# A change to a kernel

A Trainium2 kernel in Tile. Each change is traced through the code before it is run; then its result is given, and at the end why.

## The reference

~~~python
import math
import jax, jax.numpy as jnp
from jax import lax
import numpy as np
D_MODEL = 1024
BATCH = 1
SEQ = 1024
DEPTH = 2
N_A_LAYERS = DEPTH // 2
N_B_LAYERS = DEPTH - N_A_LAYERS
GLA_HEADS = 4
GLA_DK = D_MODEL // 2
GLA_DV = D_MODEL
GLA_HK = GLA_DK // GLA_HEADS
GLA_HV = GLA_DV // GLA_HEADS
GLA_GATE_RANK = 16
GLA_GATE_NORM = 16.0
GLA_CHUNK = 64
DIFF_HEADS = 8
DIFF_HD = D_MODEL // (2 * DIFF_HEADS)
DIFF_VD = 2 * DIFF_HD
DIFF_QK = DIFF_HEADS * 2 * DIFF_HD
DIFF_V = DIFF_HEADS * DIFF_VD
Q_BLOCK = 128
ROPE_THETA = 10000.0
D_FF = 2816
CONV_WIDTH = 3
EPS = 1e-6
kernel_name = 'yoco_gla_diffattn_convffn'
def rmsnorm(x, w):
    xf = x.astype(jnp.float32)
    y = xf * lax.rsqrt(jnp.mean(xf * xf, axis=-1, keepdims=True) + EPS)
    return (y * w.astype(jnp.float32)).astype(x.dtype)
def rope_tables(seq):
    pos = jnp.arange(seq, dtype=jnp.float32)
    inv = ROPE_THETA ** (-jnp.arange(0, DIFF_HD, 2, dtype=jnp.float32) / DIFF_HD)
    f = pos[:, None] * inv[None, :]
    emb = jnp.concatenate([f, f], axis=-1)
    return jnp.cos(emb), jnp.sin(emb)
def apply_rope(x, cos, sin):
    c = cos[None, :, None, None, :]
    s = sin[None, :, None, None, :]
    x1, x2 = jnp.split(x, 2, axis=-1)
    rot = jnp.concatenate([-x2, x1], axis=-1)
    return (x.astype(jnp.float32) * c + rot.astype(jnp.float32) * s).astype(x.dtype)
def gla_mix(h, w_qkvg, w_gk1, w_gk2, b_gk, onorm_w, w_o):
    B, S, _ = h.shape
    C = GLA_CHUNK
    N = S // C
    proj = h @ w_qkvg
    q, k, v, g = jnp.split(proj, [GLA_DK, 2 * GLA_DK, 2 * GLA_DK + GLA_DV], axis=-1)
    gk = jax.nn.log_sigmoid(((h @ w_gk1) @ w_gk2 + b_gk).astype(jnp.float32)) / GLA_GATE_NORM
    def heads_k(t):
        return t.astype(jnp.float32).reshape(B, N, C, GLA_HEADS, GLA_HK).transpose(0, 3, 1, 2, 4)
    q = heads_k(q) * (GLA_HK ** -0.5)
    k = heads_k(k)
    gk = heads_k(gk)
    v = v.astype(jnp.float32).reshape(B, N, C, GLA_HEADS, GLA_HV).transpose(0, 3, 1, 2, 4)
    b = jnp.cumsum(gk, axis=3)
    b_last = b[:, :, :, -1:, :]
    q_in = q * jnp.exp(b)
    k_in = k * jnp.exp(-b)
    k_end = k * jnp.exp(b_last - b)
    causal = jnp.tril(jnp.ones((C, C), dtype=bool))
    scores = jnp.einsum('bhncd,bhnjd->bhncj', q_in, k_in)
    scores = jnp.where(causal, scores, 0.0)
    o_intra = jnp.einsum('bhncj,bhnje->bhnce', scores, v)
    contrib = jnp.einsum('bhncd,bhnce->bhnde', k_end, v)
    decay = jnp.exp(b_last[:, :, :, 0, :])
    def step(state, inp):
        d, c = inp
        return d[..., None] * state + c, state
    init = jnp.zeros((B, GLA_HEADS, GLA_HK, GLA_HV), jnp.float32)
    _, s_prev = lax.scan(step, init, (jnp.moveaxis(decay, 2, 0), jnp.moveaxis(contrib, 2, 0)))
    s_prev = jnp.moveaxis(s_prev, 0, 2)
    o_inter = jnp.einsum('bhncd,bhnde->bhnce', q_in, s_prev)
    o = (o_intra + o_inter).transpose(0, 2, 3, 1, 4).reshape(B, S, GLA_HEADS, GLA_HV)
    o = rmsnorm(o.astype(h.dtype), onorm_w).reshape(B, S, GLA_DV)
    o = o * jax.nn.silu(g)
    return o @ w_o
def shared_kv(h, kv_norm_w, w_kv, cos, sin):
    B, S, _ = h.shape
    kv = rmsnorm(h, kv_norm_w) @ w_kv
    k, v = jnp.split(kv, [DIFF_QK], axis=-1)
    k = apply_rope(k.reshape(B, S, DIFF_HEADS, 2, DIFF_HD), cos, sin)
    v = v.reshape(B, S, DIFF_HEADS, DIFF_VD)
    return k, v
def diff_attn(h, k_sh, v_sh, w_q, lam_p, subln_w, w_o, lam_init, cos, sin):
    B, S, _ = h.shape
    q = apply_rope((h @ w_q).reshape(B, S, DIFF_HEADS, 2, DIFF_HD), cos, sin)
    lp = lam_p.astype(jnp.float32)
    lam = jnp.exp(jnp.sum(lp[0] * lp[1])) - jnp.exp(jnp.sum(lp[2] * lp[3])) + lam_init
    nqb = S // Q_BLOCK
    qb = jnp.moveaxis(q.reshape(B, nqb, Q_BLOCK, DIFF_HEADS, 2, DIFF_HD), 1, 0)
    kpos = jnp.arange(S)
    scale = DIFF_HD ** -0.5
    def block(args):
        qblk, i = args
        s = jnp.einsum('bqhcd,bkhcd->bhcqk', qblk, k_sh).astype(jnp.float32) * scale
        qpos = i * Q_BLOCK + jnp.arange(Q_BLOCK)
        mask = kpos[None, :] <= qpos[:, None]
        s = jnp.where(mask[None, None, None], s, -jnp.inf)
        p = jax.nn.softmax(s, axis=-1)
        a = p[:, :, 0] - lam * p[:, :, 1]
        return jnp.einsum('bhqk,bkhe->bqhe', a.astype(v_sh.dtype), v_sh)
    o = lax.map(block, (qb, jnp.arange(nqb)))
    o = jnp.moveaxis(o, 0, 1).reshape(B, S, DIFF_HEADS, DIFF_VD)
    o = rmsnorm(o, subln_w) * (1.0 - lam_init)
    return o.reshape(B, S, DIFF_V) @ w_o
def conv_ffn(h, w_in, conv_w, conv_b, w_out):
    S = h.shape[1]
    u = h @ w_in
    up = jnp.pad(u, ((0, 0), (CONV_WIDTH - 1, 0), (0, 0)))
    c = sum(up[:, j:j + S, :] * conv_w[j] for j in range(CONV_WIDTH)) + conv_b
    a, g = jnp.split(c, 2, axis=-1)
    return (jax.nn.silu(g) * a) @ w_out
def setup_inputs(seed: int = 0) -> dict:
    key = jax.random.key(seed)
    ks = jax.random.split(key, 24)
    def nrm(k, shape, scale):
        return jax.random.normal(k, shape, jnp.float32) * scale
    def gain(k, shape):
        return 1.0 + 0.02 * jax.random.normal(k, shape, jnp.float32)
    D = D_MODEL
    return {
        'x': nrm(ks[0], (BATCH, SEQ, D), 1.0),
        'attn_norm_w': gain(ks[1], (DEPTH, D)),
        'ffn_norm_w': gain(ks[2], (DEPTH, D)),
        'gla_w_qkvg': nrm(ks[3], (N_A_LAYERS, D, 2 * GLA_DK + 2 * GLA_DV), D ** -0.5),
        'gla_w_gk1': nrm(ks[4], (N_A_LAYERS, D, GLA_GATE_RANK), D ** -0.5),
        'gla_w_gk2': nrm(ks[5], (N_A_LAYERS, GLA_GATE_RANK, GLA_DK), GLA_GATE_RANK ** -0.5),
        'gla_b_gk': nrm(ks[6], (N_A_LAYERS, GLA_DK), 0.1),
        'gla_onorm_w': gain(ks[7], (N_A_LAYERS, GLA_HV)),
        'gla_w_o': nrm(ks[8], (N_A_LAYERS, GLA_DV, D), GLA_DV ** -0.5),
        'kv_norm_w': gain(ks[9], (D,)),
        'w_kv': nrm(ks[10], (D, DIFF_QK + DIFF_V), D ** -0.5),
        'diff_w_q': nrm(ks[11], (N_B_LAYERS, D, DIFF_QK), D ** -0.5),
        'diff_lambda': nrm(ks[12], (N_B_LAYERS, 4, DIFF_HD), 0.1),
        'diff_subln_w': gain(ks[13], (N_B_LAYERS, DIFF_VD)),
        'diff_w_o': nrm(ks[14], (N_B_LAYERS, DIFF_V, D), DIFF_V ** -0.5),
        'ffn_w_in': nrm(ks[15], (DEPTH, D, 2 * D_FF), D ** -0.5),
        'ffn_conv_w': nrm(ks[16], (DEPTH, CONV_WIDTH, 2 * D_FF), CONV_WIDTH ** -0.5),
        'ffn_conv_b': nrm(ks[17], (DEPTH, 2 * D_FF), 0.02),
        'ffn_w_out': nrm(ks[18], (DEPTH, D_FF, D), D_FF ** -0.5),
        'final_norm_w': gain(ks[19], (D,)),
    }
def reference(x, attn_norm_w, ffn_norm_w, gla_w_qkvg, gla_w_gk1, gla_w_gk2, gla_b_gk, gla_onorm_w, gla_w_o,
              kv_norm_w, w_kv, diff_w_q, diff_lambda, diff_subln_w, diff_w_o,
              ffn_w_in, ffn_conv_w, ffn_conv_b, ffn_w_out, final_norm_w):
    S = x.shape[1]
    cos, sin = rope_tables(S)
    h = x
    k_sh = None
    v_sh = None
    for l in range(DEPTH):
        if l == N_A_LAYERS:
            k_sh, v_sh = shared_kv(h, kv_norm_w, w_kv, cos, sin)
        a_in = rmsnorm(h, attn_norm_w[l])
        if l < N_A_LAYERS:
            h = h + gla_mix(a_in, gla_w_qkvg[l], gla_w_gk1[l], gla_w_gk2[l], gla_b_gk[l], gla_onorm_w[l], gla_w_o[l])
        else:
            j = l - N_A_LAYERS
            lam_init = 0.8 - 0.6 * math.exp(-0.3 * l)
            h = h + diff_attn(a_in, k_sh, v_sh, diff_w_q[j], diff_lambda[j], diff_subln_w[j], diff_w_o[j], lam_init, cos, sin)
        h = h + conv_ffn(rmsnorm(h, ffn_norm_w[l]), ffn_w_in[l], ffn_conv_w[l], ffn_conv_b[l], ffn_w_out[l])
    return rmsnorm(h, final_norm_w)
_drawn_inputs = setup_inputs
def setup_inputs(seed=0):
    import zlib
    import numpy as np
    out = dict(_drawn_inputs(seed))
    spreads = {}
    factors = {'ffn_norm_w': 2.716,
     'gla_onorm_w': 3.798,
     'kv_norm_w': 3.954,
     'diff_subln_w': 5.78,
     'final_norm_w': 2.83}
    for name, (base, spread) in spreads.items():
        noise = np.random.default_rng([zlib.crc32(name.encode()), seed]).standard_normal(out[name].shape)
        drawn = base * np.exp(spread * noise) if base else spread * noise
        out[name] = __import__('jax').numpy.asarray(drawn.astype(out[name].dtype))
    for name, factor in factors.items():
        out[name] = (out[name] * factor).astype(out[name].dtype)
    return out
~~~

## The kernel

This version passes the check below. Parts that the changes do not touch are left out, as marked.

~~~python
import math
from collections import deque
from contextlib import ExitStack
import concourse.bass as bass
import concourse.tile as tile
from concourse import mybir
from concourse._compat import with_exitstack
F32 = mybir.dt.float32
F32R = mybir.dt.float32r
BF16 = mybir.dt.bfloat16
AF = mybir.ActivationFunctionType
ALU = mybir.AluOpType
AX = mybir.AxisListType
P = 128
S = 1024
D = 1024
ND = D // P
NB = S // P
HALF = 512
EPS = 1e-6
GH, GK, GV, GR = 4, 128, 256, 16
AH, HD, VD = 8, 64, 128
DFF = 2816
NF = DFF // P
NSLOT = 44
T256 = 7
WIN = 4
LASTF = 3
VGP = 4
OGP = 4
LAM_INIT = 0.8 - 0.6 * math.exp(-0.3 * 1)
NEG = -3.0e38
# ... lines 33 to 59 left out
):
    nc = tc.nc
    PE, ACT, DVE, POOL = nc.tensor, nc.scalar, nc.vector, nc.gpsimd
    const = ctx.enter_context(tc.tile_pool(name="const", bufs=1))
    up = ctx.enter_context(tc.tile_pool(name="up", bufs=NSLOT))
    sm = ctx.enter_context(tc.tile_pool(name="sm", bufs=3))
    pp = ctx.enter_context(tc.tile_pool(name="pp", bufs=8, space=bass.MemoryType.PSUM))
    dram = ctx.enter_context(tc.tile_pool(name="dram", bufs=1, space=bass.MemoryType.DRAM))
    count = [0]
    def uid(s):
        count[0] += 1
        return f"{s}_{count[0]}"
    def U(name, dt=F32):
        return up.tile([P, 1026], dt, tag="u", name=uid(name))[:, 0:1024]
    def rawtile(name):
        return up.tile([P, 1024], F32, tag="raw", name=uid(name), bufs=4)
    def PS(name):
        return pp.tile([P, 512], F32, tag="p", name=uid(name))
    def H(hf):
        return slice(hf * HALF, (hf + 1) * HALF)
    def tt(eng, o, a, b, op):
        eng.tensor_tensor(out=o, in0=a, in1=b, op=op)
    def stt(eng, o, a, s, b, op0, op1):
        eng.scalar_tensor_tensor(out=o, in0=a, scalar=s, in1=b, op0=op0, op1=op1)
    def lo_of(eng, lo, x, hi, scale=1.0):
        stt(eng, lo, x, scale, hi.bitcast(F32), ALU.mult, ALU.subtract)
    ctx.enter_context(tc.manual_schedule(engines={PE.engine, ACT.engine, nc.sync.engine}))
    ACT.preload_act_table_set("natural_log_exp_and_others")
    gains_sb = const.tile([P, 6, ND], F32, name="gains_sb")
    nc.sync.dma_start(gains_sb, gains.rearrange("p (g d) -> p g d", g=6))
    ones = const.tile([P, P], F32, name="ones")
    POOL.memset(ones, 1.0)
    nhalf = const.tile([P, NB], F32, name="nhalf")
    POOL.memset(nhalf, -0.5)
    def gain(g, d):
        return gains_sb[:, g, d:d + 1]
# ... lines 96 to 103 left out
    def plan_ffn(l):
        for i in range(NF):
            plan.append((w_in[l, i], w_in[l, NF + i], "pair"))
    plan_ffn(0)
    def plan_v(c):
        for j in range(4):
            plan.append((w_v[c * 4 + j], (G_KV, 2 * j, 2)))
# ... lines 111 to 120 left out
    LOADS, AHEAD, WENG = 3, 2, DVE
    def emit_load():
        src, *g = plan[nxt[0]]
        nxt[0] += 1
        raw = rawtile("raw")
        nc.sync.dma_start(raw, src)
        if g[-1] == "pair":
            raw = raw, rawtile("raw")
            nc.sync.dma_start(raw[1], g[0])
        loaded.append((raw, g[-1]))
# ... lines 131 to 156 left out
    def halves(x, name, eng=None):
        t = U(name, F32R)
        ACT.activation(t[:, H(0)], x, AF.Copy)
        if eng is POOL:
            tt(POOL, t[:, H(1)], x, t[:, H(0)].bitcast(F32), ALU.subtract)
        else:
            lo_of(DVE, t[:, H(1)], x, t[:, H(0)])
        return t
# ... lines 165 to 183 left out
    def emit_piece():
        ready.append(next(pair[0]))
    def prefetch(n, eng=None):
        while len(ready) < n and (pair or loaded or nxt[0] < len(plan)):
            emit_split(eng)
        while nxt[0] < len(plan) and (not loaded if plan[nxt[0]][-1] == "pair" else
                                      len(loaded) + len(ready) < max(n, LOADS)):
            emit_load()
    def take():
        prefetch(1)
        r = ready.popleft()
        prefetch(AHEAD)
        return r
    def proj_half(w, X, hf, ps=None, ks=range(ND)):
        wh, wl = (t.rearrange("p (k n) -> p k n", k=ND) for t in w)
        o = PS("pf") if ps is None else ps
        for k in ks:
            xh, xl = X[k]
            PE.matmul(o, wh[:, k], xh[:, H(hf)], start=(k == 0), stop=False)
            PE.matmul(o, wl[:, k], xh[:, H(hf)], start=False, stop=False)
            PE.matmul(o, wh[:, k], xl[:, H(hf)], start=False, stop=(k == ND - 1))
        return o
    def proj_F(w, X):
        return [proj_half(w, X, hf) for hf in range(2)]
    def rsqrt_small(y, ssq_ps, n, width, eps=None):
        m = sm.tile([P, NB], F32, tag="rs_m", name=uid("rs_m"))[:, 0:width]
        t = sm.tile([P, NB], F32, tag="rs_t", name=uid("rs_t"))[:, 0:width]
        y0 = sm.tile([P, NB], F32, tag="rs_y", name=uid("rs_y"))[:, 0:width]
# ... lines 212 to 220 left out
    def bcast_rows(col8, hf):
        ps = PS("rb")
        for b in range(4):
            c = col8[:, 4 * hf + b:4 * hf + b + 1]
            PE.matmul(ps[:, b * P:(b + 1) * P], c.broadcast_to([P, P]), ident, start=True, stop=True)
        return ps
    def split(x, scale=1.0, eng=DVE):
        xh = U("xh", F32R)
        xl = U("xl", F32R)
        ACT.activation(xh, x, AF.Copy, scale=scale)
        if eng is POOL:
            tt(POOL, xl, x, xh.bitcast(F32), ALU.subtract)
        else:
            lo_of(DVE, xl, x, xh, scale)
        return xh, xl
    class Norm:
        pool_adds = ND - 1
        def __init__(self, g=None, want_split=True):
            self.X, self.n, self.g, self.want = [], 0, g, want_split
        def add(self, x):
            d = self.n
            self.n += 1
            if self.want:
                self.X.append(split(x, scale=1.0 if self.g is None else gain(self.g, d)))
            if d == 0:
                self.acc = U("ssq")
                ACT.activation(self.acc, x, AF.Square)
            else:
                sq = U("sq")
                ACT.activation(sq, x, AF.Square)
                tt(POOL if d < self.pool_adds else DVE, self.acc, self.acc, sq, ALU.add)
        def finish1(self):
            st = PS("st")
            for b in range(NB):
                PE.matmul(st[:, b:b + 1], self.acc[:, b * P:(b + 1) * P], ones[:, 0:1], start=True, stop=True)
            self.rtok = sm.tile([P, NB], F32, tag="rtok", name=uid("rtok"), bufs=2)
            rsqrt_small(self.rtok, st[:, 0:NB], D, NB)
        def finish2(self):
            self.rbc = U("rbc")
            for hf in range(2):
                DVE.tensor_copy(self.rbc[:, H(hf)], bcast_rows(self.rtok, hf))
    class Wide(Norm):
        pool_adds = ND // 2
        def __init__(self, g, hs):
            super().__init__(g, False)
            self.hs, self.xs, self.f = hs, [], {q: [] for q in ("11", "21", "22", "t1", "t2", "t3", "t4")}
# ... lines 267 to 290 left out
    class Late:
        def __init__(self, g=None):
            self.g, self.X, self.begun = g, [None] * ND, set()
            self.acc = U("ssq")
            self.rtok = sm.tile([P, NB], F32, tag="rtok", name=uid("rtok"), bufs=2)
            self.rbc = U("rbc")
# ... lines 297 to 313 left out
        def finish1(self, hf):
            st = PS("st")
            for b in range(4):
                c = hf * HALF + b * P
                PE.matmul(st[:, b:b + 1], self.acc[:, c:c + P], ones[:, 0:1], start=True, stop=True)
            rsqrt_small(self.rtok[:, 4 * hf:4 * hf + 4], st[:, 0:4], D, 4)
        def finish2(self, hf):
            DVE.tensor_copy(self.rbc[:, H(hf)], bcast_rows(self.rtok, hf))
            if self.g is None:
                return
            for d in range(ND):
                o = self.X[d][:, H(hf)]
                tt(POOL if d % 3 == 2 else DVE, o, o, self.rbc[:, H(hf)], ALU.mult)
                nc.sync.dma_start(out[d][:, H(hf)], o)
    hs = [[dram.tile([P, S], F32, name=f"hs{l}_{d}") for d in range(ND)] for l in range(2)]
    td = [[dram.tile([P, 7, 2, HALF], F32, name=f"td{l}_{j}") for j in range((NF // 2 + 1) // 2)] for l in range(2)]
# ... lines 330 to 336 left out
    X = nm.X
    tps = proj_F(take(), X)
    ident = const.tile([P, P], F32, name="ident")
# ... lines 340 to 345 left out
    bgk_sb = const.tile([P, GH], F32, name="bgk_sb")
# ... lines 347 to 351 left out
    def blocks(t):
        return t.rearrange("p (b t) -> p b t", t=P)
    class Decay:
        def __init__(self, hd):
            self.hd = hd
        def gate(self):
            bias = bgk_sb[:, self.hd:self.hd + 1]
            ab = U("ab")
            self.mn = U("mn")
            for hf in range(2):
                gp = PS("gp")
                PE.matmul(gp, g2h[:, self.hd * P:(self.hd + 1) * P], T[:, H(hf)], start=True, stop=True)
                ACT.activation(ab[:, H(hf)], gp, AF.Abs, bias=bias)
                DVE.tensor_scalar(out=self.mn[:, H(hf)], in0=gp, scalar1=bias, scalar2=0.0, op0=ALU.add, op1=ALU.min)
            ACT.activation(ab, ab, AF.Exp, scale=-1.0)
            ACT.activation(ab, ab, AF.Ln, bias=1.0)
            tt(POOL, self.mn, self.mn, ab, ALU.subtract)
        def scan(self):
            b = self.b = U("b")
            for n in range(NB):
                tk = slice(n * P, (n + 1) * P)
                DVE.tensor_tensor_scan(out=b[:, tk], data0=ones, data1=self.mn[:, tk], initial=0.0,
                                       op0=ALU.mult, op1=ALU.add)
            self.dm = U("dm")
            tt(POOL, blocks(self.dm), blocks(b), blocks(b)[:, :, 63:64].broadcast_to([P, NB, P]), ALU.subtract)
        def exps(self):
            self.ep = U("ep")
            ACT.activation(self.ep, self.dm, AF.Exp, scale=inv)
            ACT.activation(self.dm, self.dm, AF.Exp, scale=-inv)
            ACT.activation(self.b, self.b, AF.Exp, scale=inv)
            self.dec = sm.tile([P, NB], F32, tag="dec", name=uid("dec"), bufs=2)
            DVE.tensor_copy(self.dec, blocks(self.b)[:, :, P - 1])
    class Head:
        def __init__(self, hd):
            self.hd = hd
            self.V = [U("v"), U("v")]
            self.W = [U("wg"), U("wg")]
            self.og, self.a, self.ssq = {}, {}, {}
            self.st = None
        def q(self, hf):
            if hf == 0:
                self.w = take()
                self.qps = []
            self.qps.append(proj_half(self.w, X, hf))
        def q_out(self):
            self.qr = U("qr")
            for hf in range(2):
                tt(DVE, self.qr[:, H(hf)], self.qps[hf], nm.rbc[:, H(hf)], ALU.mult)
        def k(self, hf):
            if hf == 0:
                self.w = take()
                self.kps = []
            else:
                prefetch(VGP)
            self.kps.append(proj_half(self.w, X, hf))
        def k_out(self):
            self.km = U("kr")
            for hf in range(2):
                tt(DVE, self.km[:, H(hf)], self.kps[hf], nm.rbc[:, H(hf)], ALU.mult)
            del self.kps, self.qps, self.w
        def decayed(self, dk):
            self.dec = dk.dec
            tt(DVE, self.km, self.km, dk.dm, ALU.mult)
            self.qm = U("qm")
            stt(DVE, self.qm, self.qr, qscale, dk.ep, ALU.mult, ALU.mult)
            self.ke = U("ke")
            tt(POOL, blocks(self.ke), blocks(self.km), blocks(dk.ep)[:, :, P - 1:P].broadcast_to([P, NB, P]), ALU.mult)
            stt(DVE, self.qr, self.qr, qscale, dk.b, ALU.mult, ALU.mult)
            self.qi = self.qr
        def vg(self, n):
# ... lines 422 to 439 left out
            sg = sm.tile([P, GV], F32, tag="t256", name=uid("sg"), bufs=T256)
# ... lines 441 to 445 left out
        def scores(self, n):
# ... lines 447 to 451 left out
            sc = sm.tile([P, P], F32, tag="t128", name=uid("sc"), bufs=5)
# ... lines 453 to 456 left out
            if n < NB - 1:
                ket = sm.tile([P, P], F32, tag="t128", name=uid("ket"), bufs=5)
                DVE.tensor_copy(ket, wk[:, P:2 * P])
            self.a[n] = sc, ket, wk
        def outputs(self, n):
# ... lines 462 to 473 left out
            if n < NB - 1:
                s = sm.tile([P, GV], F32, tag="t256", name=uid("state"), bufs=T256)
                if n == 0:
                    DVE.tensor_copy(s, wk[:, 2 * P:4 * P])
                else:
                    stt(DVE, s, self.st, self.dec[:, n:n + 1], wk[:, 2 * P:4 * P], ALU.mult, ALU.add)
                self.st = s
            if i == 0:
                self.ssq[j] = sm.tile([P, NB], F32, tag="ossq", name=uid("ossq"), bufs=2)
            junk = sm.tile([P, GV], F32, tag="t256", name=uid("junk"), bufs=T256)
            ACT.activation(junk, o, AF.Square, accum_out=self.ssq[j][:, i:i + 1])
            w = self.W[j][:, i * GV:(i + 1) * GV]
            tt(DVE, w, o, w, ALU.mult)
        def norm(self, j):
            ro = sm.tile([P, NB], F32, tag="ro", name=uid("ro"), bufs=2)
            rsqrt_small(ro[:, 0:4], self.ssq[j][:, 0:4], GV, 4)
            for i in range(4):
                w = self.W[j][:, i * GV:(i + 1) * GV]
                ACT.activation(w, w, AF.Copy, scale=ro[:, i:i + 1])
        def turn(self, j):
            og = self.og[j] = U("og")
            for e in range(2):
                tp = PS("tp")
                for i in range(4):
                    PE.transpose(tp[:, i * P:(i + 1) * P], self.W[j][:, i * GV + e * P:i * GV + (e + 1) * P], ident)
                DVE.tensor_copy(og[:, H(e)], tp)
    od = [dram.tile([P, 2, S], F32, name=f"od{i}") for i in range(GH - 1)]
    def spill(hd, head, j):
        if hd < GH - 1:
            nc.sync.dma_start(od[hd][:, :, H(j)], head.og.pop(j).rearrange("p (e t) -> p e t", e=2))
    decs = [Decay(hd) for hd in range(GH)]
    hds = [None] * GH
    def begin(hd):
        hds[hd] = Head(hd)
    side = {}
    def after(hd, u, f, *a):
        side.setdefault(12 * hd + u, []).append((f, a))
    def gate_rank():
        tf = U("tf")
        for hf in range(2):
            tt(DVE, tf[:, H(hf)], tps[hf], nm.rbc[:, H(hf)], ALU.mult)
        ACT.activation(T, tf, AF.Copy)
        lo_of(DVE, T[32:64], tf[32:64], T[32:64])
    T = U("T", F32R)
    after(0, 1, nm.finish1)
    after(0, 3, nm.finish2)
    after(0, 3, gate_rank)
    for f, u in ((lambda: hds[0].q_out(), 3), (lambda: hds[0].k_out(), 3), (decs[0].gate, 4), (decs[0].scan, 5),
                 (decs[0].exps, 6), (lambda: hds[0].decayed(decs[0]), 6)):
        after(0, u, f)
    for hd in range(GH):
        lag = 3 if hd == 0 else 0
        def call(name, *a, hd=hd):
            getattr(hds[hd], name)(*a)
        if hd > 0:
            after(hd, 1, call, "q_out")
            after(hd, 3, call, "k_out")
            after(hd, 3, lambda hd=hd: hds[hd].decayed(decs[hd]))
        for n in range(NB):
            after(hd, 5 + n + lag, call, "scores", n)
            after(hd, 6 + n + lag, call, "outputs", n)
        for j in range(2):
            after(hd, 9 + 4 * j + lag, call, "norm", j)
            after(hd, 11 + 4 * j + lag, call, "turn", j)
            after(hd, 11 + 4 * j + lag, lambda hd=hd, j=j: spill(hd, hds[hd], j))
        if hd < GH - 1:
            after(hd, 9, decs[hd + 1].gate)
            after(hd, 10, decs[hd + 1].scan)
            after(hd, 11, decs[hd + 1].exps)
    O = []
    def og_load(k):
        t = rawtile("ogr")
        nc.sync.dma_start(t, od[k // 2][:, k % 2])
        O.append(split(t))
    for k in range(OGP):
        after(GH - 1, 12 - OGP + k, og_load, k)
    def run_side(u):
        for f, a in side.pop(u, ()):
            f(*a)
    for hd in range(GH):
        begin(hd)
        for u in range(12):
            if u < 2:
                hds[hd].q(u)
            elif u < 4:
                hds[hd].k(u - 2)
            else:
                hds[hd].vg(u - 4)
            run_side(12 * hd + u)
    del X
    nf = Wide(G_FFN0, hs[0])
    wos = [take() for _ in range(2)]
    pss = [[PS("wo"), PS("wo")] for _ in range(2)]
    for k in range(ND - 2):
        for d in range(2):
            for hf in range(2):
                proj_half(wos[d], O, hf, pss[d][hf], [k])
        run_side(12 * GH + k)
        if k + OGP < ND - 2:
            og_load(k + OGP)
    prev = hds[GH - 1]
    for e in range(2):
        oh, ol = U("oh", F32R), U("ol", F32R)
        for j in range(2):
            src = prev.og[j][:, H(e)]
            ACT.activation(oh[:, H(j)], src, AF.Copy)
            lo_of(DVE, ol[:, H(j)], src, oh[:, H(j)])
        O.append((oh, ol))
    for d in range(ND):
        t = U("h")
        nc.sync.dma_start(t, xT[d])
        if d >= 2:
            wos.append(take())
            pss.append([None, None])
        for hf in range(2):
            ps = proj_half(wos[d], O, hf, pss[d][hf], range(ND - 2 if d < 2 else 0, ND))
            tt(DVE, t[:, H(hf)], ps, t[:, H(hf)], ALU.add)
        wos[d] = None
        nf.add(t)
    del O, wos, pss, t
    cv = const.tile([P, 2, 2 * NF, 4], F32, name="cv")
    nc.sync.dma_start(cv, conv.rearrange("p (l f c) -> p l f c", l=2, c=4))
    def ffn(l, nm, g):
        nonlocal AHEAD
        nonlocal LOADS
        F = nm.f
        FS = ("11", "t2", "21", "t3", "t1", "t4", "22")
        up_tiles = {}
        def mid(i, n, o):
            ua, ug = up_tiles[i]
            a1, a2, g1, g2 = (t[:, 2 + q * HALF:2 + (q + 1) * HALF] for t in (ua, ug) for q in range(2))
            if n == 0:
                ACT.activation(a1, o, AF.Copy)
            elif n == 1:
                tt(DVE, a2, o, a1, ALU.add)
                if i == 0:
                    POOL.tensor_copy(a1, g2)
            elif n == 2:
                tt(DVE, g2 if i == 0 else a1, o, a1, ALU.add)
            elif n == 3:
                tt(DVE, g1, o, a2, ALU.add)
            elif n == 4:
                tt(DVE, g2, o, g1, ALU.add)
                tt(DVE, a2, o, a2, ALU.add)
            elif n == 5:
                tt(DVE, g1, o, g1, ALU.add)
                tt(POOL, ug[:, 2:2 + S], ug[:, 2:2 + S], nm.rbc, ALU.mult)
            else:
                tt(DVE, a2, o, a2, ALU.add)
                tt(POOL, ua[:, 2:2 + S], ua[:, 2:2 + S], nm.rbc, ALU.mult)
        def product(i, n):
            if n == 0:
                ut = [up.tile([P, 1026], F32, tag="u", name=uid("u")) for _ in range(2)]
                for t in ut:
                    POOL.memset(t[:, 0:2], 0.0)
                up_tiles[i] = ut
            w = take()
            o = PS("pf")
            fs = F[FS[n]]
            for k in range(ND // 2):
                wh, wl = w[:, k * P:(k + 1) * P], w[:, HALF + k * P:HALF + (k + 1) * P]
                xh, xl = fs[k][:, H(0)], fs[k][:, H(1)]
                PE.matmul(o, wh, xh, start=(k == 0), stop=False)
                PE.matmul(o, wl, xh, start=False, stop=False)
                PE.matmul(o, wh, xl, start=False, stop=(k == ND // 2 - 1))
            return o
        def conv_0(f, ut):
            c = U("c")
            ACT.activation(c, ut[:, 2:2 + S], AF.Identity, scale=cv[:, l, f, 2:3], bias=cv[:, l, f, 3:4])
            return c
        def conv_1(f, ut, c):
            stt(DVE, c, ut[:, 1:1 + S], cv[:, l, f, 1:2], c, ALU.mult, ALU.add)
            stt(DVE, c, ut[:, 0:S], cv[:, l, f, 0:1], c, ALU.mult, ALU.add)
        ca, cg = {}, {}
        def conv_a(i):
            ca[i] = conv_0(i, up_tiles[i][0])
            conv_1(i, up_tiles[i][0], ca[i])
            up_tiles[i][0] = None
        def conv_g0(i):
            cg[i] = conv_0(NF + i, up_tiles[i][1])
            conv_1(NF + i, up_tiles.pop(i)[1], cg[i])
        def conv_g1(i):
            gt = cg.pop(i)
            ACT.activation(gt, gt, AF.Silu)
            a = ca.pop(i)
            tt(DVE, a, a, gt, ALU.mult)
            ca["m" if i % 2 == 0 else "a"] = a
            if i % 2 == 1:
                mix(i)
        spills = []
        def spill_m():
            for dst, src in spills:
                nc.sync.dma_start(dst, src.rearrange("p (n t) -> p n t", n=2) if len(dst.shape) == 3 else src)
            spills.clear()
        def mix(i):
            m, a = ca.pop("m"), ca.pop("a")
            b11, b12, b21, b22 = m[:, H(0)], m[:, H(1)], a[:, H(0)], a[:, H(1)]
            q, e = divmod(i // 2, 2)
            dst = td[l][q][:, :, e]
            t, u = U("mt"), U("mt")
            tt(POOL, t[:, H(0)], b12, b11, ALU.subtract)
            tt(POOL, t[:, H(1)], b22, t[:, H(0)], ALU.subtract)
            tt(POOL, b12, b22, b12, ALU.subtract)
            tt(POOL, u[:, H(0)], b21, t[:, H(1)], ALU.subtract)
            spills.extend([(dst[:, 2:4], a), (dst[:, 0:2], m), (dst[:, 4:6], t), (dst[:, 6], u[:, H(0)])])
        NJ = NF // 2
        CG = (0, 1, 2, 4, 6)
        SRC = (0, 1, 5, 4, 3, 6, 2)
        E, O, lp, rp, rraw, acc, ht = {}, {}, {}, {}, {}, {}, []
        t1, t2 = {}, {}
        def load_w(f):
            t = (O if f % 2 else E)[f // 2] = U("wo")
            nc.sync.dma_start(t, w_out[l, f])
        def load_r(n, j):
            if n < 7:
                r = rraw[n, j] = rawtile("tr")
                k = min(2, NJ - j)
                nc.sync.dma_start(r[:, 0:k * HALF].rearrange("p (e t) -> p e t", e=k), td[l][j // 2][:, SRC[n], 0:k])
        def factors(n, j):
            a, b = ((w[j][:, H(0)], w[j][:, H(1)]) if j in w else (None, None) for w in (E, O))
            if n == 0:
                x = a[0]
            elif n == 1:
                x = U("ws")[:, H(0)]
                tt(POOL, x, a[0], a[1], ALU.subtract)
            elif n == 2:
                x = a[0]
                tt(POOL, a[1], a[1], b[1], ALU.add)
                tt(DVE, x, a[1], x, ALU.subtract)
            elif n == 3:
                x = a[1]
            elif n == 4:
                x = a[0]
                tt(POOL, x, b[0], x, ALU.subtract)
                del E[j]
            elif n == 5:
                x = b[1]
            else:
                x = b[0]
                del O[j]
            lp[n, j] = halves(x, "lp")
            rp[n, j] = halves(rraw[n, j - j % 2][:, H(j % 2)], "rp")
            if j % 2 == 1 or j == NJ - 1:
                del rraw[n, j - j % 2]
        def unit(n, j, d):
            if (n, d) not in acc:
                acc[n, d] = PS("out")
            o, w, x = acc[n, d], lp[n, j], rp[n, j]
            wh, wl = w[:, d * P:(d + 1) * P], w[:, HALF + d * P:HALF + (d + 1) * P]
            PE.matmul(o, wh, x[:, H(0)], start=(j == 0), stop=False)
            PE.matmul(o, wl, x[:, H(0)], start=False, stop=False)
            PE.matmul(o, wh, x[:, H(1)], start=False, stop=(j == NJ - 1))
        def gather(n, d):
            o = acc.pop((n, d))
            if n < 2:
                t = (t1, t2)[n]
                if d % 2 == 0:
                    t[d // 2] = U("pt")
                ACT.activation(t[d // 2][:, H(d % 2)], o, AF.Copy)
                return
            h11, h12, h21, h22 = (ht[k][:, H(q)] for k in (d, d + 4) for q in range(2))
            if n == 2:
                p1, p7 = t1[d // 2][:, H(d % 2)], t2[d // 2][:, H(d % 2)]
                tt(POOL, h11, h11, p1, ALU.add)
                tt(DVE, p1, o, p1, ALU.add)
                tt(DVE, p7, p1, p7, ALU.add)
                tt(POOL, h12, h12, p1, ALU.add)
                tt(POOL, h21, h21, p7, ALU.add)
                tt(DVE, h22, h22, p7, ALU.add)
                if d % 2 == 1:
                    del t1[d // 2], t2[d // 2]
            elif n == 3:
                tt(DVE, h12, o, h12, ALU.add)
                tt(DVE, h22, o, h22, ALU.add)
            elif n == 4:
                tt(DVE, h12, o, h12, ALU.add)
            elif n == 5:
                tt(DVE, h21, o, h21, ALU.add)
            else:
                tt(DVE, h11, o, h11, ALU.add)
                sink.add(d, 0, ht[d])
        AHEAD = WIN
        for i in range(NF):
            for p, n in enumerate(range(7) if i else (0, 2, 1, 3, 4, 5, 6)):
                if i == NF - 1:
                    AHEAD, LOADS = min(WIN, 6 - p), 0
                    if p > 0:
                        load_w(2 * p - 2)
                    if p in (3, 5):
                        load_r(0, p - 3)
                    if p > 4:
                        factors(0, p - 5)
                mid(i, n, product(i, n))
                if i == NF - 1:
                    del F[FS[n]]
                if i == 0 and n == 1:
                    nm.finish1()
                if i == 0 and n == 4:
                    nm.finish2()
                if i > 0 and n == 2:
                    conv_a(i - 1)
                if i > 0 and n == 3:
                    conv_g0(i - 1)
                    if i < NF - 1:
                        conv_g1(i - 1)
                if n == 4:
                    spill_m()
        steps = [(n, j) for n in range(7) for j in range(NJ)]
        for g_, (n, j) in enumerate(steps):
            if g_ == CG[0]:
                conv_g1(NF - 2)
            if g_ == CG[1]:
                conv_a(NF - 1)
            if g_ == CG[2]:
                conv_g0(NF - 1)
            if g_ == CG[3]:
                conv_g1(NF - 1)
            if g_ == CG[4]:
                spill_m()
            if 0 <= g_ + 6 < NJ:
                load_w(2 * (g_ + 6))
            if 8 <= g_ < 8 + NJ:
                load_w(2 * (g_ - 8) + 1)
            if 19 <= g_ < 19 + ND:
                t = U("h")
                nc.sync.dma_start(t, hs[l][g_ - 19])
                ht.append(t)
            if g_ + 4 < len(steps) and steps[g_ + 4][1] % 2 == 0:
                load_r(*steps[g_ + 4])
            if g_ + 2 < len(steps):
                factors(*steps[g_ + 2])
            if n == 4 and j == NJ - 1:
                sink = Late(g)
            if n == 6:
                AHEAD, LOADS = 2, 3
                if j > 5:
                    prefetch(min(4, j - 5))
                if j >= NJ - LASTF:
                    continue
            for d in range(4):
                unit(n, j, d)
            del lp[n, j], rp[n, j]
            if j == NJ - 1:
                for d in range(4):
                    gather(n, d)
            if n == 5 and j < ND:
                sink.add(j, 1, ht[j])
            if n == 5 and j == ND:
                sink.finish1(1)
            if n == 5 and j == ND + 2:
                sink.finish2(1)
            if n == 6 and j < 4:
                sink.add(j + 4, 0, ht[j + 4])
        for d in range(4):
            for j in range(NJ - LASTF, NJ):
                unit(6, j, d)
            gather(6, d)
        lp.clear()
        rp.clear()
        return sink
    nkv = ffn(0, nf, None)
    first[0] = True
    AHEAD = 2
    lp = U("lp")[:, 0:4 * HD].rearrange("p (a d) -> p a d", a=4)
    nc.sync.dma_start(lp, lam_p.rearrange("p (a d) -> p a d", a=4))
    sub_sb = const.tile([P, 1], F32, name="sub_sb")
    nc.sync.dma_start(sub_sb, subln)
    maskb = const.tile([P, P], BF16, name="maskb")
    identb = const.tile([P, P], BF16, name="identb")
    DVE.tensor_copy(identb, ident)
    mraw = U("mraw")[:, 0:P]
    nc.sync.dma_start(mraw, maskb_t)
    DVE.tensor_copy(maskb, mraw)
    X = nkv.X
    ls = sm.tile([P, 2], F32, tag="ls", name="ls", bufs=1)
    lj = U("lj")[:, 0:2 * HD].rearrange("p (a d) -> p a d", a=2)
    for j in range(2):
        tt(DVE, lj[:, j], lp[:, 2 * j], lp[:, 2 * j + 1], ALU.mult)
    DVE.tensor_reduce(out=ls, in_=lj, axis=AX.X, op=ALU.add)
    le = sm.tile([P, 2], F32, tag="le", name="le", bufs=1)
    ACT.activation(le, ls, AF.Exp)
    nlam = const.tile([P, 1], F32, name="nlam")
    tt(DVE, nlam, le[:, 1:2], le[:, 0:1], ALU.subtract)
    DVE.tensor_scalar(out=nlam, in0=nlam, scalar1=-LAM_INIT, scalar2=None, op0=ALU.add)
    sub_w = const.tile([P, 1], F32, name="sub_w")
    DVE.tensor_scalar(out=sub_w, in0=sub_sb, scalar1=1.0 - LAM_INIT, scalar2=None, op0=ALU.mult)
    vd = [dram.tile([NB, P, 512], F32, name=f"vd{c}") for c in range(2)]
    kd = [dram.tile([P, S], F32, name=f"kd{i}") for i in range(AH)]
    qd = [dram.tile([P, S], F32, name=f"qd{i}") for i in range(AH)]
    def v_block(c, n, ws):
        vp = PS("vp")
        tk = slice(n * P, (n + 1) * P)
        for k in range(ND):
            xh, xl = X[k]
            wh = ws[k // 2][0][:, H(k % 2)]
            wl = ws[k // 2][1][:, H(k % 2)]
            PE.matmul(vp, xh[:, tk], wh, start=(k == 0), stop=False)
            PE.matmul(vp, xh[:, tk], wl, start=False, stop=False)
            PE.matmul(vp, xl[:, tk], wh, start=False, stop=(k == ND - 1))
        return vp
    def v_out(c, n, vp):
        vt = U("vt")[:, 0:512]
        ACT.activation(vt, vp, AF.Copy, scale=nkv.rtok[:, n:n + 1])
        nc.sync.dma_start(vd[c][n], vt)
    vws = {}
    def v_unit(c, k, n):
        if k == 0:
            vws[c] = [take() for _ in range(4)]
        vp = v_block(c, n, vws[c])
        if k == NB - 1:
            del vws[c]
        return vp
    pend = []
    for c in range(2):
        for k, n in enumerate((4, 5, 6, 7, 0, 1, 2, 3)):
# ... lines 889 to 904 left out
    def rope_end():
        while tails:
            dst, y, xw = tails.popleft()
            tt(POOL, xw, xw, sinr, ALU.mult)
            tt(POOL, y, y, xw, ALU.add)
            nc.sync.dma_start(dst, y)
# ... lines 911 to 929 left out
    def kq_units(hh):
        return [(rope_unit, dst, sc, hf, part) for dst, sc in ((kd[hh], 1.0), (qd[hh], HD ** -0.5))
                for hf in range(2) for part in range(2)]
    class Attn:
        def __init__(self, hh):
            self.KS, self.q, self.qb = [], [], {}
            self.p, self.ah, self.al, self.sp, self.sq = {}, {}, {}, {}, {}
            self.hh, self.raw, self.vraw = hh, deque(), deque()
# ... lines 938 to 952 left out
        def k_stack(self):
            r = self.raw.popleft()
            hi = U("sh", F32R)
            ACT.activation(hi, r, AF.Copy)
            tt(POOL, hi[HD:P], r[HD:P], hi[HD:P].bitcast(F32), ALU.subtract)
            self.KS.append(hi)
        def v_split(self):
            self.vh, self.vl = split(self.vraw.popleft(), eng=POOL)
        def q_split(self, i):
            qs = slice(i * P, (i + 1) * P)
            qh = sm.tile([P, 2 * P], F32R, tag="t256", name=uid("qh"), bufs=T256)
            ql = sm.tile([P, 2 * P], F32R, tag="t256", name=uid("ql"), bufs=T256)
            for c in range(2):
                o = slice(c * P, (c + 1) * P)
                ACT.activation(qh[:, o], self.q[c][:, qs], AF.Copy)
                tt(POOL, ql[:, o], self.q[c][:, qs], qh[:, o].bitcast(F32), ALU.subtract)
            self.qb[i] = qh, ql
        def begin(self):
            self.osb = U("osb")
            self.ss = sm.tile([P, NB], F32, tag="ss", name=uid("ss"), bufs=2)
            self.s2 = sm.tile([P, NB], F32, tag="s2", name=uid("s2"), bufs=2)
        def scores(self, i):
            L = (i + 1) * P
# ... lines 976 to 990 left out
        def weights(self, i):
            L = (i + 1) * P
            sps = self.sp.pop(i)
            mx = sm.tile([P, 2, 2], F32, tag="mx", name=uid("mx"))
            sums = sm.tile([P, 2, 2], F32, tag="sums", name=uid("sums"))
# ... lines 996 to 1010 left out
        def combine(self, i):
            L = (i + 1) * P
            es, sums = self.p[i]
            if L > HALF:
                tt(DVE, sums[:, :, 0], sums[:, :, 0], sums[:, :, 1], ALU.add)
            rc = sm.tile([P, 2], F32, tag="rc", name=uid("rc"))
            DVE.reciprocal(rc[:, 0:1], sums[:, 1, 0:1])
            stt(DVE, rc[:, 1:2], sums[:, 0, 0:1], nlam, rc[:, 0:1], ALU.mult, ALU.mult)
            stt(DVE, es[0][:, 0:L], es[1][:, 0:L], rc[:, 1:2], es[0][:, 0:L], ALU.mult, ALU.add)
            stt(DVE, self.s2[:, i:i + 1], sums[:, 0, 0:1], EPS, sums[:, 0, 0:1], ALU.mult, ALU.mult)
# ... lines 1021 to 1041 left out
        def values(self, p):
# ... lines 1043 to 1051 left out
            sq = sm.tile([P, 256], F32, tag="t256", name=uid("osq"), bufs=T256)
# ... lines 1053 to 1055 left out
        def squares(self, p):
            st = PS("sv")
            sq = self.sq.pop(p)
            for j in range(2):
                PE.matmul(st[:, j:j + 1], sq[:, j * P:(j + 1) * P], ones[:, 0:1], start=True, stop=True)
            DVE.tensor_copy(self.ss[:, 2 * p:2 * p + 2], st[:, 0:2])
        def norm(self):
            self.ro = sm.tile([P, NB], F32, tag="ro", name=uid("ro"), bufs=2)
            rsqrt_small(self.ro, self.ss, VD, NB, self.s2)
        def finish(self):
            for hf in range(2):
                stt(DVE, self.osb[:, H(hf)], self.osb[:, H(hf)], sub_w, bcast_rows(self.ro, hf), ALU.mult, ALU.mult)
    osp = [dram.tile([P, S], F32, name=f"osp{i}") for i in range(AH - 2)]
    h, on, wdo = [], [], {}
    n1 = Wide(G_FFN1, hs[1])
    def residual(d):
        t = U("h")
        tt(DVE, t, X[d][0].bitcast(F32), X[d][1].bitcast(F32), ALU.add)
        X[d] = None
        h.append(t)
    osr = deque()
    def o_load(q):
        t = U("osr")
        nc.sync.dma_start(t, osp[q])
        osr.append(t)
    def o_split():
        on.append(split(osr.popleft()))
# ... lines 1083 to 1109 left out
    AHEAD, LOADS = 1, 2
# ... lines 1111 to 1118 left out
    WENG = DVE
    fill = {s: [] for s in range(-2, steps)}
    def spread(units, s0, s1):
        n = s1 - s0 + 1
        for s in range(n):
            fill[s0 + s] += units[len(units) * s // n:len(units) * (s + 1) // n]
# ... lines 1125 to 1131 left out
    for s in range(-2, steps + 5):
# ... lines 1133 to 1185 left out
        if s == steps - 1:
            AHEAD, LOADS, WENG = 2, 3, DVE
# ... lines 1188 to 1201 left out
def _layout(inputs):
# ... lines 1203 to 1207 left out
    def pd(v):
        return v.reshape(-1, P).T
    a["gains"] = c(np.concatenate([pd(f["attn_norm_w"][0]), pd(f["ffn_norm_w"][0]), pd(f["ffn_norm_w"][1]),
                                   pd(f["kv_norm_w"]), pd(f["attn_norm_w"][1]), pd(f["final_norm_w"])], axis=1))
    def kt(w, k0=0, nk=ND):
        return w.reshape(ND, P, -1)[k0:k0 + nk].transpose(1, 0, 2).reshape(P, -1)
# ... lines 1214 to 1234 left out
    def cols(w):
        return c(np.stack([kt(w[:, i * P:(i + 1) * P]) for i in range(w.shape[1] // P)]))
    a["w_go"] = cols(f["gla_w_o"][0])
    a["w_in"] = c(np.stack([cols(f["ffn_w_in"][l]) for l in range(2)]))
    cw = np.concatenate([f["ffn_conv_w"], f["ffn_conv_b"][:, None]], axis=1)
    a["conv"] = c(cw.reshape(2, 4, 2 * NF, P).transpose(3, 0, 2, 1).reshape(P, -1))
    a["w_out"] = c(f["ffn_w_out"].reshape(2, NF, P, D))
    wkv = f["w_kv"]
    a["w_v"] = c(np.stack([kt(wkv[:, 1024 + g * 512:1024 + (g + 1) * 512], 2 * j, 2) for g in range(2) for j in range(4)]))
    def rope_cols(w):
        return cols(w.reshape(D, AH, 2, 2, HD // 2).transpose(0, 1, 3, 2, 4).reshape(D, D))
# ... lines 1246 to 1259 left out
_INS = ["xT", "gains", "gk1", "gk2", "bgk", "onorm", "w_gla", "w_go", "w_in", "conv", "w_out", "w_v", "w_k", "w_q",
        "lam_p", "subln", "w_do", "cos_t", "sin_t", "ident_t", "maskb_t"]
def kernel(**inputs):
# ... lines 1263 to 1268 left out
    for name in _INS:
        arrays[f"in_{name}"] = a[name]
        args.append(nc.dram_tensor(f"in_{name}", a[name].shape, mybir.dt.from_np(a[name].dtype),
                                   kind="ExternalInput").ap())
    args.append(nc.dram_tensor("out_0", (ND, P, S), F32, kind="ExternalOutput").ap())
# ... lines 1274 to 1279 left out
~~~

## The check

Each version is built for the chip and then run in the instruction-level simulator with its race detector on. The run must end, and the outputs must be finite and agree with the reference within bounds. A version can fail by a data race, a semaphore race, a deadlock, NaN or inf, wrong values, a read of memory that it has not written, or a refusal by the build. The simulator fills memory that was never written with NaN and refuses most reads of bytes that still belong to an earlier tile. Tile gives a tile its slot at its first write; tiles of one tag take their slots in the order in which the code first writes them, while other ready work may be reordered; a deadlock over slots is found when the kernel is built. The race detector takes semaphore waits and drains, with what follows from them, as order. Queue order serves between TensorE's matmuls and transposes, except in the row-tile case below; on another engine it does not order a compute instruction's write after an earlier compute instruction's read, whatever the distance. It also counts as data races, when nothing orders them, two engines on one PSUM bank and 32-partition quadrant, reads included; two matmuls from different row tiles of one tiling mode into one bank and quadrant; and two Pool instructions in which different Q7 cores both read or both write the same 16 partitions, the cores being counted from each operand's start partition. A wait on an engine's compute instruction covers its earlier compute instructions. Most reads of SBUF or PSUM bytes last written under another tensor's name are refused, padding included.

## Change 1, to the kernel above

~~~diff
--- before.py
+++ after.py
@@ -675,9 +675,11 @@
             tt(POOL, t[:, H(1)], b22, t[:, H(0)], ALU.subtract)
             tt(POOL, b12, b22, b12, ALU.subtract)
             tt(POOL, u[:, H(0)], b21, t[:, H(1)], ALU.subtract)
+            if i == NF - 1:
+                rraw[0, i // 2] = m
             spills.extend([(dst[:, 2:4], a), (dst[:, 0:2], m), (dst[:, 4:6], t), (dst[:, 6], u[:, H(0)])])
         NJ = NF // 2
-        CG = (0, 1, 2, 4, 6)
+        CG = (0, 2, 4, 6, 8)
         SRC = (0, 1, 5, 4, 3, 6, 2)
         E, O, lp, rp, rraw, acc, ht = {}, {}, {}, {}, {}, {}, []
         t1, t2 = {}, {}
@@ -685,7 +687,7 @@
             t = (O if f % 2 else E)[f // 2] = U("wo")
             nc.sync.dma_start(t, w_out[l, f])
         def load_r(n, j):
-            if n < 7:
+            if (n, j) != (0, NJ - 1):
                 r = rraw[n, j] = rawtile("tr")
                 k = min(2, NJ - j)
                 nc.sync.dma_start(r[:, 0:k * HALF].rearrange("p (e t) -> p e t", e=k), td[l][j // 2][:, SRC[n], 0:k])
~~~

### Trace

1. The hunks.
 - `mix`: for `i == NF - 1`, `rraw[0, i // 2] = m` registers an SBUF tile of tag "u" as the raw factor. Nothing is copied.
 - `CG` goes from (0,1,2,4,6) to (0,2,4,6,8), moving the tail `conv_a`, `conv_g0`, `conv_g1` and `spill_m`.
 - `load_r`: the guard becomes `(n, j) != (0, NJ - 1)`, dropping one tile of tag "raw" and one DMA read of `td[l][5]`.

2. Key and closure. NF = 22 and NJ = 11, so i = 21 gives key (0, 10). `rraw` is bound in `ffn` before the product loop, and the first `mix` call comes inside that loop, so the closure finds it. `factors(0, 10)` reads `rraw[n, j - j % 2]` = `rraw[0, 10]`, the same key.

3. Does the key exist in time? `conv_g1(NF - 1)` runs at g = 6 and calls `mix(21)`. `factors(*steps[g_ + 2])` reaches (0, 10) at g = 8, two steps later. `del rraw[0, 10]` then happens through `j == NJ - 1`. Present at the read and deleted once.

4. Are the bytes right? The old load used `SRC[0]` = 0 with k = min(2, 1) = 1, so it read `td[l][5][:, 0, 0]`. The spill writes `dst[:, 0:2]` from `m`, whose first half is b11. `halves` now takes `m[:, H(0)]`, also b11. `mix` writes only `b12` in `m`, by `tt(POOL, b12, b22, b12, ...)`; b11 is only read there. The values are identical fp32.

5. Who writes b11? `m` is the "c" tile of i = 20: `conv_0` by ACT, two `stt` by DVE, then `tt(DVE, a, a, gt, ALU.mult)` in `conv_g1(20)` at g = 0. It covers all 1024 columns under that tile's name. ACT reads it in `halves` at g = 8 and DVE reads it in `lo_of`; Tile tracks both against the DVE product. POOL's write to columns 512 to 1023 does not overlap.

6. Are the delayed calls in a legal order? `ca[20]` and `cg[20]` are made at i = 21, n = 2 and 3, and popped at g = 0. `conv_a(21)` at g = 2 reads `up_tiles[21][0]`; `conv_g0(21)` at g = 4 pops entry 1; `conv_g1(21)` at g = 6 pops `ca[21]` and `cg[21]`. Each dictionary entry precedes its use.

7. Could a DRAM read now precede its spill? Block q = 5 is written by `spill_m` at g = 8. Its first remaining reader is `load_r(1, 10)`, with g + 4 = 21, so g = 17. Then (2, 10) comes at 28. At g = 4, `load_r(0, 8)` reads `td[l][4]`, whose j = 8 and 9 came from mixes 17 and 19, the latter spilled at i = 20, n = 4. `load_r(1, 0)` at g = 7 reads `td[l][0]`, also spilled long before. The one read that would have run too early, (0, 10) at g = 6, is exactly the call the guard drops. Other calls all have n < 7, so removing that test changes nothing.

8. Can longer lives exhaust tag "u" on the manually ordered sync queue? At g = 7 the live tiles are E: 11, lp and rp: up to three pairs, 6, and m, a, t, u: 4, with the gate tile finishing. That is about 22 of 44, plus a norm tile or two; `LOADS` = 0 stops new weight loads. All F factors had their last matmul at i = 21. At g = 8, `spill_m` stands before the first O load. The heavy stretch is near g = 24 to 32 (E 11, O 11, ht 8, lp/rp 6, t1/t2 4, ws 1 = 41), when m, a, t and u are already gone. Growth never meets that peak.

9. Tag "raw" has 4 slots. The sequence of loads keeps its order and loses one member, so no wait is added. Queue cycle? ACT at g = 8 waits for the g = 0 product; the spill waits for POOL work of g = 6. Nothing there waits on a later step.

10. Operand legality. `m` is fp32 in SBUF, [P, 512] when sliced, as the raw tile was; ACT Copy into F32R and DVE subtract are unchanged in form. The second layer repeats the same numbers with a fresh `rraw`.

11. Forecast. The riskiest new access is ACT's read of `m[:, H(0)]` at g = 8. It is closed by `mix` leaving b11 untouched and by the key set at g = 6. The later spill is closed by `load_r(1, 10)` at g = 17. A pass is expected; the residual risk is unseen slot pressure.

Verdict before the run: it passes the check (chance of passing: 93 in 100).

### Result

The version passed the check.

## Why change 1 passed

A near version produced NaN or inf:

~~~text
NonfiniteError: td0_5_99 has 65536 nan elements, 100%
~~~

From that version to this one:

~~~diff
--- before.py
+++ after.py
@@ -676,4 +676,6 @@
             tt(POOL, b12, b22, b12, ALU.subtract)
             tt(POOL, u[:, H(0)], b21, t[:, H(1)], ALU.subtract)
+            if i == NF - 1:
+                rraw[0, i // 2] = m
             spills.extend([(dst[:, 2:4], a), (dst[:, 0:2], m), (dst[:, 4:6], t), (dst[:, 6], u[:, H(0)])])
         NJ = NF // 2
@@ -686,5 +688,5 @@
             nc.sync.dma_start(t, w_out[l, f])
         def load_r(n, j):
-            if n < 7:
+            if (n, j) != (0, NJ - 1):
                 r = rraw[n, j] = rawtile("tr")
                 k = min(2, NJ - j)
~~~

With `CG[4]` now 8, `spill_m` for the last pair runs at step 8. The load of the last raw factor, `load_r(0, 10)`, falls at `g_` = 6 because `g_ + 4` = 10. The first kernel had `CG[4]` = 6, and `spill_m` stands above `load_r` in the loop body, so the write came first.

The near version lacks both listed hunks. Its DMA reads `td[0][5]` before any spill into it, and the message reports td0_5 with 65536 NaN elements. That is 128 × 512, exactly the slice `[:, SRC[0], 0:1]`.

The passing version skips that call with `(n, j) != (0, NJ - 1)` and takes the tile from SBUF through `rraw[0, i // 2] = m`. `mix(21)` sets the key at step 6, and `factors(0, 10)` uses it at step 8. It reads `m[:, H(0)]`, which is b11. `mix` writes only b12 in `m`, so these are the bytes the spill would have stored. The next read of `td[0][5]` is `load_r(1, 10)` at step 17, after the spill.

The deciding rule, from the check and the message: a DMA issued before the code that writes a DRAM tile reads unwritten memory. Tile orders accesses as traced and cannot supply a later write.

On a chip. No chip run of this version is shown, and a pass in the simulator leaves that open.

The trace in hindsight. The forecast was right. Step 7 decided it: it placed `load_r(0, 10)` at step 6, ahead of the spill at step 8, and saw that the guard drops exactly this read. Steps 3 and 4 closed the replacement by key time and by bytes. The near run confirms that early read.

Step 8 is false in "ws 1 = 41" for steps 24 to 32. `U("ws")` is made only in `factors` with n = 1, so at `g_` 9 to 19; the listed tiles there sum to 40. The build settles the slot doubt for tag "u" that step 11 left open. No step rested on left-out lines.

To carry over. When the write of a DRAM tile is moved later in an unrolled loop, compute the loop step of every prefetching read of that tile. For each read that falls before the write, check that it is dropped and that its SBUF substitute holds the same unmodified bytes.
